# A change to a kernel

A Trainium2 kernel in Tile for eight cores. Each change is traced through the code before it is run; then its result is given, and at the end why.

## The inputs

From the reference program:

~~~python
D_MODEL = 1024
BATCH = 1
SEQ = 1024
DEPTH = 1
CHUNK = 64
EPS = 1e-6
D_MIX = D_MODEL
SB_HEADS = 8
SB_HEAD_DIM = 64
SB_WIDTH = SB_HEADS * SB_HEAD_DIM
SB_QBLOCK = 128
GDN_HEADS = 4
GDN_HEAD_DIM = 128
GDN_WIDTH = GDN_HEADS * GDN_HEAD_DIM
CONV_WIDTH = 4
SB_QKV_COLS = 3 * SB_WIDTH
GDN_QKV_COLS = 3 * GDN_WIDTH
GDN_GATE_COLS = GDN_WIDTH
IN_COLS = SB_QKV_COLS + GDN_QKV_COLS + GDN_GATE_COLS + 2 * GDN_HEADS
PEER_HEADS = 8
N_KEYS = 128
N_EXPERTS = N_KEYS * N_KEYS
PEER_TOPK = 16
PEER_QDIM = 256
PEER_HALF = PEER_QDIM // 2
PEER_TOKEN_BLOCK = 128
kernel_name = "hybrid_sbattn_gdn_peer_layer"
_drawn_inputs = setup_float32
def setup_float32(seed: int = 0) -> dict:
    key = jax.random.key(0)
    ks = jax.random.split(key, 18)
    f32 = jnp.float32
    nrm = lambda k, shape, sc: jax.random.normal(k, shape, f32) * sc
    dt = jnp.exp(jax.random.uniform(ks[8], (DEPTH, GDN_HEADS), f32, np.log(1e-3), np.log(1e-1)))
    return {
        "x": jax.random.normal(ks[0], (BATCH, SEQ, D_MODEL), f32),
        "norm1_w": 1.0 + nrm(ks[1], (DEPTH, D_MODEL), 0.02),
        "w_in": nrm(ks[2], (DEPTH, D_MODEL, IN_COLS), D_MODEL ** -0.5),
        "sb_q_norm_w": 1.0 + nrm(ks[3], (DEPTH, SB_HEAD_DIM), 0.02),
        "sb_k_norm_w": 1.0 + nrm(ks[4], (DEPTH, SB_HEAD_DIM), 0.02),
        "sb_out_norm_w": 1.0 + nrm(ks[5], (DEPTH, SB_WIDTH), 0.02),
        "gdn_conv_w": nrm(ks[6], (DEPTH, CONV_WIDTH, GDN_QKV_COLS), CONV_WIDTH ** -0.5),
        "gdn_a_log": jnp.log(jax.random.uniform(ks[7], (DEPTH, GDN_HEADS), f32, 1.0, 16.0)),
        "gdn_dt_bias": dt + jnp.log(-jnp.expm1(-dt)),
        "gdn_out_norm_w": 1.0 + nrm(ks[9], (DEPTH, GDN_HEAD_DIM), 0.02),
        "w_out": nrm(ks[10], (DEPTH, D_MIX, D_MODEL), D_MIX ** -0.5),
        "norm2_w": 1.0 + nrm(ks[11], (DEPTH, D_MODEL), 0.02),
        "peer_w_q": nrm(ks[12], (DEPTH, D_MODEL, PEER_HEADS * PEER_QDIM), D_MODEL ** -0.5),
        "peer_sub_keys_1": nrm(ks[13], (DEPTH, PEER_HEADS, N_KEYS, PEER_HALF), PEER_HALF ** -0.5),
        "peer_sub_keys_2": nrm(ks[14], (DEPTH, PEER_HEADS, N_KEYS, PEER_HALF), PEER_HALF ** -0.5),
        "peer_u": nrm(ks[15], (DEPTH, N_EXPERTS, D_MODEL), D_MODEL ** -0.5),
        "peer_v": nrm(ks[16], (DEPTH, N_EXPERTS, D_MODEL), PEER_TOPK ** -0.5),
    }
def setup_float32(seed=0):
    import zlib
    import numpy as np
    out = dict(_drawn_inputs(seed))
    spreads = {}
    factors = {'sb_q_norm_w': 5.4,
     'sb_k_norm_w': 6.286,
     'sb_out_norm_w': 10.346,
     'gdn_out_norm_w': 15.937,
     'norm2_w': 13.164}
    for name, (base, spread) in spreads.items():
        noise = np.random.default_rng([zlib.crc32(name.encode()), seed]).standard_normal(out[name].shape)
        drawn = base * np.exp(spread * noise) if base else spread * noise
        out[name] = __import__('jax').numpy.asarray(drawn.astype(out[name].dtype))
    for name, factor in factors.items():
        out[name] = (out[name] * factor).astype(out[name].dtype)
    return out
def setup_inputs():
    return {k: jnp.asarray(v).astype(jnp.bfloat16) for k, v in setup_float32(0).items()}
~~~

## The kernel

This version passes the check below. Parts that the changes do not touch are left out, as marked.

~~~python
from contextlib import ExitStack
import ml_dtypes
import numpy as np
import concourse.bass as bass
from concourse import mybir
from concourse.kernels.custom_comms.mesh import (
    tile_mesh_allgather_device,
    tile_mesh_alltoall_device,
    tile_mesh_reducescatter_device,
)
F32 = mybir.dt.float32
F16 = mybir.dt.float16
BF = mybir.dt.bfloat16
U32 = mybir.dt.uint32
AF = mybir.ActivationFunctionType
ALU = mybir.AluOpType
AX = mybir.AxisListType
EPS = 1e-6
GROUPS = [list(range(8))]
DBG = None
def input_shard_spec():
    all8 = ("core_a", "core_b", "hbm")
    return {
        "peer_u": (None, all8, None),
        "peer_v": (None, all8, None),
        "gdn_a_log": (None, ("core_a", "core_b")),
        "gdn_dt_bias": (None, ("core_a", "core_b")),
    }
def _consts():
    i = np.arange(128)
    p, f = i[:, None], i[None, :]
    c16 = [np.eye(128)]
# ... lines 33 to 55 stand in the diff
def bc_last(ap, n):
    return ap.unsqueeze(2).to_broadcast([ap.shape[0], ap.shape[1], n])
def kernel(tc, ins, outs):
    nc = tc.nc
    PE, ACT, DVE, POOL, SP = nc.tensor, nc.scalar, nc.vector, nc.gpsimd, nc.sync
    out = outs[0][0]
    pid = nc.partition_id()
    x = ins["x"][0]
    w_in = ins["w_in"][0]
    PS = bass.MemoryType.PSUM
    es = ExitStack()
    base = es.enter_context(tc.tile_pool(name="base", bufs=1))
    c16n, cbfn, c32n = _consts()
    c16 = base.tile([128, c16n.shape[1]], F16, name="c16")
    cbf = base.tile([128, cbfn.shape[1]], BF, name="cbf")
# ... lines 71 to 80 stand in the diff
    DVE.memset(lnq[:], float(np.log(128.0**-0.5)))
    one = base.tile([128, 1], F32, name="one")
    DVE.memset(one[:], 1.0)
    mhalf = base.tile([128, 16], F32, name="mhalf")
    DVE.memset(mhalf[:], -0.5)
    wfull = base.tile([128, 8, 128], F32, name="wfull")
    xown = base.tile([128, 1024], BF, name="xown")
    osend = base.tile([128, 8, 128], F32, name="osend")
    n2w = base.tile([128, 1024], BF, name="n2w")
    pid2 = pid // 2
    wv = w_in.rearrange("(k p) c -> p k c", p=128)
    right0 = ExitStack()
    UTp = right0.enter_context(tc.tile_pool(name="utp", bufs=1, side="right", reuse_waits="tile"))
    UT = UTp.tile([128, 8, 2048], BF, name="UT")
    right = ExitStack()
    A = right.enter_context(tc.tile_pool(name="ra", bufs=1, side="right"))
    pa = ExitStack()
    G = pa.enter_context(tc.tile_pool(name="g", bufs=1))
    US = pa.enter_context(tc.tile_pool(name="us", bufs=4))
    W16 = A.tile([128, 8, 520], F16, name="W16")
    wraw = W16[:].bitcast(BF)
    wg16 = A.tile([128, 8, 512], F16, name="wg16")
    wgraw = wg16[:].bitcast(BF)
# ... lines 104 to 140 stand in the diff
    PO = ps1.enter_context(tc.tile_pool(name="po", bufs=1, space=PS))
    def pjt(*shape):
        t = PJ.tile([128, 512], F32, name="pj")
        if len(shape) == 2:
            return t[:, 0 : shape[0] * shape[1]].rearrange("p (a b) -> p a b", a=shape[0])
        return t[:, 0 : shape[0]] if shape else t[:]
    ss1 = base.tile([128, 1], F32, name="ss1")
    rs1 = base.tile([128, 1], F32, name="rs1")
    xn = A.tile([128, 1024], F16, name="xn")
    hTo = A.tile([128, 8, 128], F16, name="hTo")
    hA = A.tile([128, 8, 8, 128], F16, name="hA")
    man = ExitStack()
    man.enter_context(tc.manual_schedule(engines={mybir.EngineType.Activation}))
    ACT.activation(osend[:].rearrange("p a b -> p (a b)"), xown[:], AF.Square, scale=1.0 / 32, accum_out=ss1[:])
    POOL.tensor_scalar(rs1[:], ss1[:], EPS, None, op0=ALU.add)
    POOL.tensor_tensor(rs1[:], rs1[:], mhalf[:, 0:1], op=ALU.pow)
    DVE.tensor_scalar(xn[:], xown[:], rs1[:, 0:1], None, op0=ALU.mult)
    pt = PT.tile([128, 8, 128], F16, name="pt")
    for k in range(8):
        PE.transpose(pt[:, k, :], xn[:, k * 128 : (k + 1) * 128], id16)
    DVE.tensor_copy(hTo[:], pt[:])
    tile_mesh_allgather_device(
        tc,
        hA[:].rearrange("p r k t -> p r (k t)"),
        hTo[:].rearrange("p k t -> p (k t)"),
# ... lines 166 to 176 stand in the diff
        for k in range(8):
            PE.transpose(ptu[:, k, :], ur[:, k * 128 : k * 128 + 128], idbf)
# ... lines 179 to 226 stand in the diff
        pj = pjt(4, 128)
        for b in range(4):
            for k in range(8):
                PE.matmul(pj[:, b, 0:72], hA[:, hf * 4 + b, k, :], W16[:, k, 448:520], start=k == 0, stop=k == 7)
        DVE.tensor_copy(ab[:, hf * 4 : hf * 4 + 4, :], pj[:, :, 64:72])
        DVE.tensor_copy(vnat[:, hf * 4 : hf * 4 + 4, :], pj[:, :, 0:64])
    W4 = pa.enter_context(tc.tile_pool(name="w4", bufs=1))
    g = G.tile([128, 8], F32, name="gg")
    beta = G.tile([128, 8], F32, name="beta")
    ya = G.tile([128, 8], F32, name="ya")
    t1 = G.tile([128, 8], F32, name="t1")
    t2 = G.tile([128, 8], F32, name="t2")
    nA = G.tile([128, 1], F32, name="nA")
    bcol = G.tile([128, 8], F32, name="bcol")
    ACT.preload_act_table_set("natural_log_exp_and_others")
    ACT.activation(nA[:], adtf[:, 0:1], AF.Exp)
    DVE.tensor_scalar(ya[:].unsqueeze(2), ab[:, :, bass.ds(pid2, 1)], adtf[:, 1:2], None, op0=ALU.add)
    DVE.tensor_copy(bcol[:].unsqueeze(2), ab[:, :, bass.ds(pid2 + 4, 1)])
    ACT.activation(t1[:], ya[:], AF.Abs)
    ACT.activation(t1[:], t1[:], AF.Exp, scale=-1.0)
    ACT.activation(t1[:], t1[:], AF.Ln, bias=one[:])
    DVE.tensor_scalar(t2[:], ya[:], 0.0, None, op0=ALU.max)
    DVE.tensor_tensor(t1[:], t1[:], t2[:], op=ALU.add)
    DVE.tensor_scalar(g[:], t1[:], nA[:, 0:1], -1.0, op0=ALU.mult, op1=ALU.mult)
    ACT.activation(bcol[:], bcol[:], AF.Exp, scale=-1.0)
    DVE.tensor_scalar(bcol[:], bcol[:], 1.0, None, op0=ALU.add)
    DVE.reciprocal(beta[:], bcol[:])
    GT = W4.tile([128, 8, 128], F32, name="GT", tag="gt")
    DVE.tensor_tensor(GT[:], bc_mid(tri32, 8), bc_last(g[:], 128), op=ALU.mult)
# ... lines 256 to 262 stand in the diff
    PE.matmul(pgc, tri32, g[:], start=True, stop=True)
    DVE.tensor_copy(Gc[:], pgc)
    expG = G.tile([128, 8], F32, name="expG")
    egl = G.tile([128, 8], F32, name="egl")
    eGL = G.tile([128, 8], F32, name="eGL")
    ACT.activation(expG[:], Gc[:], AF.Exp)
    ACT.activation(egl[:], Gbc[:, :, 127], AF.Exp)
    DVE.tensor_tensor(eGL[:], Gbc[:, :, 127], Gc[:], op=ALU.subtract)
    ACT.activation(eGL[:], eGL[:], AF.Exp)
    d1 = W4.tile([128, 8, 128], F32, name="d1", tag="gt")
# ... lines 273 to 280 stand in the diff
    POOL.tensor_tensor(E[:], E[:], bc_last(beta[:], 128), op=ALU.mult)
    def proj(c0, c1, hf):
        m = c1 - c0
        pj = pjt()
        for k in range(8):
            PE.matmul(pj[0:m, :], W16[:, k, c0:c1], hA[:, hf * 4 : hf * 4 + 4, k, :], start=k == 0, stop=k == 7)
# ... lines 287 to 350 stand in the diff
        h4 = slice(hf * 4, hf * 4 + 4)
        pkk = pjt(4, 128)
        for c in range(4):
            cs = slice((hf * 4 + c) * 128, (hf * 4 + c) * 128 + 128)
            PE.matmul(pkk[:, c, :], gq[:, 1, cs], gq[:, 1, cs], start=True, stop=True)
        DVE.tensor_tensor(AA[:, h4, :], pkk[:], E[:, h4, :], op=ALU.mult)
        pkq = pjt(4, 128)
        for c in range(4):
            cs = slice((hf * 4 + c) * 128, (hf * 4 + c) * 128 + 128)
            PE.matmul(pkq[:, c, :], gq[:, 1, cs], gq[:, 0, cs], start=True, stop=True)
        DVE.tensor_tensor(iT[:, h4, :], pkq[:], ET[:, h4, :], op=ALU.mult)
    rw = G.tile([128, 8, 192], F16, name="rw")
    kd = G.tile([128, 8, 128], F16, name="kd")
    bg = G.tile([128, 8], F32, name="bg")
    DVE.tensor_tensor(bg[:], beta[:], expG[:], op=ALU.mult)
    ptk = PT.tile([128, 8, 128], F16, name="pt")
    for c in range(8):
        PE.transpose(ptk[:, c, :], gq[:, 1, c * 128 : c * 128 + 128], id16)
    DVE.tensor_tensor(rw[:, :, 64:192], ptk[:], bc_last(bg[:], 128), op=ALU.mult)
    DVE.tensor_tensor(kd[:], ptk[:], bc_last(eGL[:], 128), op=ALU.mult)
    ptv = PT.tile([128, 8, 64], F16, name="pt")
    for c in range(8):
        PE.transpose(ptv[:, c, :], vs[:, c * 128 : c * 128 + 128], id16[0:64, 0:64])
    DVE.tensor_tensor(rw[:, :, 0:64], ptv[:], bc_last(beta[:], 64), op=ALU.mult)
    SB = pa.enter_context(tc.tile_pool(name="sb", bufs=2))
    def sb_a(i):
        L = 128 * (i + 1)
        s = SB.tile([128, 1025], F32, name="s")
        POOL.memset(s[:, L : L + 1], 1.0)
        for c0 in range(0, L, 512):
            n = min(512, L - c0)
            pz = pjt()
            PE.matmul(pz[:, 0:n], qT[:, 0, i * 128 : i * 128 + 128], qT[:, 1, c0 : c0 + n], start=True, stop=True)
            ACT.activation(s[:, c0 : c0 + n], pz[:, 0:n], AF.Sigmoid, scale=-0.125)
# ... lines 385 to 391 stand in the diff
        ptw = PT.tile([128, 8, 128], F16, name="pt")
        for kb in range(i + 1):
            PE.transpose(ptw[:, kb, :], w[:, kb * 128 : kb * 128 + 128], id16)
        wT = SB.tile([128, 8, 128], F16, name="wT")
        DVE.tensor_copy(wT[:, 0 : i + 1, :], ptw[:, 0 : i + 1, :])
        po = pjt()
        for kb in range(i + 1):
            PE.matmul(po[:, 0:64], wT[:, kb, :], vnat[:, kb, :], start=kb == 0, stop=kb == i)
        DVE.tensor_copy(osend[:, i, 0:64], po[:, 0:64])
    TU = pa.enter_context(tc.tile_pool(name="tu", bufs=2))
# ... lines 402 to 408 stand in the diff
            def uu(c):
                return id16 if l == 0 else Um[hf][:, c, :]
            def tt_(c):
                return id16 if l == 0 else Tm[hf][:, c, :]
            p1 = pjt(4, 128)
            for c in range(4):
                PE.matmul(p1[:, c, :], AA[:, hf * 4 + c, :], uu(c), start=True, stop=True)
            P1 = TU.tile([128, 4, 128], F16, name=f"P1{hf}")
            DVE.tensor_tensor(P1[:], p1, bc_mid(lmask[l], 4), op=ALU.mult)
            pu = pjt(4, 128)
            for c in range(4):
                PE.matmul(pu[:, c, :], id16, uu(c), start=True, stop=False)
                PE.matmul(pu[:, c, :], tt_(c), P1[:, c, :], start=False, stop=True)
            nU = TU.tile([128, 4, 128], F16, name=f"nU{hf}")
            ACT.copy(nU[:], pu)
            if l < 6:
                pt_ = pjt(4, 128)
                for c in range(4):
                    PE.matmul(pt_[:, c, :], P1[:, c, :], tt_(c), start=True, stop=True)
                nT = TU.tile([128, 4, 128], F16, name=f"nT{hf}")
                DVE.tensor_tensor(nT[:], pt_, bc_mid(id16, 4) if l == 0 else Tm[hf][:], op=ALU.add)
                Tm[hf] = nT
# ... lines 431 to 440 stand in the diff
        for c in range(2):
            cc = c2 * 2 + c
            PE.matmul(pw[:, c, :], Um[cc // 4][:, cc % 4, :], rw[:, cc, :], start=True, stop=True)
        ACT.copy(uw[:, c2 * 2 : c2 * 2 + 2, :], pw)
    MT = G.tile([128, 8, 128], F16, name="MT")
    RT = G.tile([128, 8, 128], F16, name="RT")
    for hf in range(2):
        pm = pjt(4, 128)
# ... lines 449 to 457 stand in the diff
            PE.matmul(pr[:, c, :], uw[:, cc, 64:192], iT[:, cc, :], start=True, stop=True)
        DVE.tensor_tensor(RT[:, hf * 4 : hf * 4 + 4, :], qdT[:, hf * 4 : hf * 4 + 4, :], pr[:], op=ALU.subtract)
    S16 = G.tile([128, 8, 64], F16, name="S16")
    pS = PO.tile([128, 8, 64], F32, name="pS")
    for c in range(7):
        PE.matmul(pS[:, c, :], kd[:, c, :], uw[:, c, 0:64], start=c == 0, stop=False, skip_group_check=True)
    for c in range(7):
        if c > 0:
            PE.matmul(pS[:, c, :], MT[:, c, :], S16[:, c - 1, :], start=False, stop=c == 6, skip_group_check=True)
        DVE.tensor_copy(S16[:, c, :], pS[:, c, :])
    pgo = pjt(8, 64)
    for c in range(8):
        PE.matmul(pgo[:, c, :], iT[:, c, :], uw[:, c, 0:64], start=True, stop=c == 0)
# ... lines 471 to 477 stand in the diff
    wqp = right.enter_context(tc.tile_pool(name="wqp", bufs=1, side="right", reuse_waits="tile"))
    wq = wqp.tile([128, 8, 2048], BF, name="wq")
    keysT = wqp.tile([128, 16, 128], BF, name="keysT")
    wout = wqp.tile([128, 8, 1024], BF, name="wout")
    wov = ins["w_out"][0]
    wqv = ins["peer_w_q"][0].rearrange("(k p) c -> p k c", p=128)
    SP.dma_start(out=wout[0:64, :, :], in_=wov[0:512, :].rearrange("(r p) d -> p r d", p=64))
    SP.dma_start(out=wout[64:128, :, :], in_=wov[512:1024, :].rearrange("(r p) d -> p r d", p=64))
    for k in range(0, 8, 2):
        SP.dma_start(out=wq[:, k : k + 2, :], in_=wqv[:, k : k + 2, :])
    for hh, nm in enumerate(["peer_sub_keys_1", "peer_sub_keys_2"]):
        kr = US.tile([128, 8, 128], BF, name="kraw", tag="ur")
        SP.dma_start(out=kr[:], in_=ins[nm][0].rearrange("h k d -> k h d"))
        ptu = PT.tile([128, 8, 128], BF, name="pt")
# ... lines 492 to 498 stand in the diff
    POOL.tensor_scalar(nss[:], nss[:], 1.0 / 64, EPS, op0=ALU.mult, op1=ALU.add)
# ... lines 500 to 515 stand in the diff
    P3 = ps3.enter_context(tc.tile_pool(name="p3", bufs=2, space=PS))
    P3c = ps3.enter_context(tc.tile_pool(name="p3c", bufs=2, space=PS))
    P3b = ps3.enter_context(tc.tile_pool(name="p3b", bufs=1, space=PS))
    msq = DP.tile([128, 8, 64], F32, name="msq")
    mss = DP.tile([128, 8], F32, name="mss")
    gss = DP.tile([128, 8], F32, name="gss")
    mix = DP.tile([128, 8, 128], F16, name="mix")
    DVE.tensor_tensor(msq[:], mixr[:, :, 64:128], mixr[:, :, 64:128], op=ALU.mult)
    DVE.tensor_reduce(mss[:], msq[:], axis=AX.X, op=ALU.add)
    DVE.tensor_tensor(
        gss[:].rearrange("p (a b) -> p a b", b=2),
        mss[:, 0::2].unsqueeze(2).to_broadcast([128, 4, 2]),
        mss[:, 1::2].unsqueeze(2).to_broadcast([128, 4, 2]),
        op=ALU.add,
    )
    POOL.tensor_scalar(gss[:], gss[:], 1.0 / 128, EPS, op0=ALU.mult, op1=ALU.add)
    POOL.tensor_tensor(gss[:], gss[:], mhalf[:, 0:8], op=ALU.pow)
# ... lines 533 to 559 left out
    tile_mesh_allgather_device(
# ... lines 561 to 564 left out
        replica_groups=GROUPS,
# ... lines 566 to 571 left out
    for hf in range(2):
# ... lines 573 to 578 left out
    for c4 in range(4):
        pq = P3.tile([128, 4, 128], F32, name="px")
        for c in range(4):
            cc = c4 * 4 + c
# ... lines 583 to 585 left out
    pscs = []
    for c4 in range(4):
        psc = P3c.tile([128, 4, 128], F32, name="psc")
        for c in range(4):
            PE.matmul(psc[:, c, :], qq[:, c4 * 4 + c, :], keysT[:, c4 * 4 + c, :], start=True, stop=True)
        pscs.append(psc)
    v16 = DP.tile([128, 16, 16], F32, name="v16")
    i16 = DP.tile([128, 16, 16], U32, name="i16")
    TK = D.enter_context(tc.tile_pool(name="tk", bufs=2))
    for hh in range(16):
        rep = TK.tile([128, 128], F32, name="rep")
        DVE.max(v16[:, hh, 0:8], pscs[hh // 4][:, hh % 4, :])
        DVE.match_replace(rep[:], v16[:, hh, 0:8], pscs[hh // 4][:, hh % 4, :], -3e38)
        DVE.max(v16[:, hh, 8:16], rep[:])
        DVE.max_index(i16[:, hh, 0:8], v16[:, hh, 0:8], pscs[hh // 4][:, hh % 4, :])
        DVE.max_index(i16[:, hh, 8:16], v16[:, hh, 8:16], rep[:])
# ... lines 602 to 649 stand in the diff
    DVE.tensor_copy(geT[:], pge[:])
    D.close()
    ps3.close()
    right.close()
    R2 = right0.enter_context(tc.tile_pool(name="r2", bufs=1, side="right", reuse_waits="tile"))
    V = R2.tile([128, 16, 1024], BF, name="V")
    vv = ins["peer_v"][0].rearrange("(e p) d -> p e d", p=128)
    for e in range(0, 16, 4):
        SP.dma_start(out=V[:, e : e + 4, :], in_=vv[:, e : e + 4, :])
    Gs = [R2.tile([128, 8, 16, 64], BF, name="Gs0")]
    Gr = [None, None]
    F = es.enter_context(tc.tile_pool(name="f", bufs=2, reuse_waits="tile"))
    PGG = es.enter_context(tc.tile_pool(name="pgb", bufs=2, space=PS))
# ... lines 663 to 681 stand in the diff
            Gs[0][:].rearrange("q s k t -> q s (k t)"),
            replica_groups=GROUPS,
        )
        for e in range(16):
            pu = PU.tile([128, 8, 64], F32, name="pu")
            for k in range(8):
                PE.matmul(
                    pu[:], UT[:, k, e * 128 : e * 128 + 128], hnA[:, :, k, p * 64 : p * 64 + 64], start=k == 0, stop=k == 7
                )
            ACT.activation(act[:, e, p], pu[:], AF.Gelu_apprx_tanh)
        for e in range(16):
            DVE.tensor_tensor(act[:, e, p], act[:, e, p], Gr[p][:, :, e, :], op=ALU.mult)
    for p in range(2):
        for m2 in range(2):
            part = F.tile([128, 2, 1024], BF, name="part")
            for mi in range(2):
# ... lines 698 to 713 left out
            tile_mesh_reducescatter_device(
# ... lines 715 to 718 left out
                replica_groups=GROUPS,
# ... lines 720 to 732 left out
~~~

## The check

Each version is built for the chip and then run in the instruction-level simulator with its race detector on. The run must end, and the outputs must be finite and agree with the reference within bounds. A version can fail by a data race, a semaphore race, a deadlock, NaN or inf, wrong values, a read of memory that it has not written, or a refusal by the build. The simulator fills memory that was never written with NaN and refuses most reads of bytes that still belong to an earlier tile. Tile gives a tile its slot at its first write; tiles of one tag take their slots in the order in which the code first writes them, while other ready work may be reordered; a deadlock over slots is found when the kernel is built. The race detector takes semaphore waits and drains, with what follows from them, as order. Queue order serves between TensorE's matmuls and transposes, except in the row-tile case below; on another engine it does not order a compute instruction's write after an earlier compute instruction's read, whatever the distance. It also counts as data races, when nothing orders them, two engines on one PSUM bank and 32-partition quadrant, reads included; two matmuls from different row tiles of one tiling mode into one bank and quadrant; and two Pool instructions in which different Q7 cores both read or both write the same 16 partitions, the cores being counted from each operand's start partition. A wait on an engine's compute instruction covers its earlier compute instructions. Most reads of SBUF or PSUM bytes last written under another tensor's name are refused, padding included.

## Change 1, to the kernel above

~~~diff
--- before.py
+++ after.py
@@ -33,23 +33,10 @@
     for l in range(7):
         up = ((f >> l) == (p >> l) + 1) & ((f >> (l + 1)) == (p >> (l + 1)))
         c16.append(-up.astype(np.float32))
-    m = np.zeros((128, 1024))
-    m[:, 896:] = f >= p
-    c16.append(m)
+    c16.append(f >= p)
     c16 = np.concatenate(c16, axis=1).astype(np.float16)
-    cbf = np.concatenate([np.eye(128), np.ones((128, 128)), np.broadcast_to(f, (128, 128))], axis=1)
-    cbf = cbf.astype(ml_dtypes.bfloat16)
-    c32 = np.concatenate(
-        [
-            np.eye(128),
-            np.ones((128, 128)),
-            (p <= f).astype(np.float32),
-            np.where(f < p, 0.0, -1e30),
-            np.where(f >= p, 0.0, -1e30),
-            np.broadcast_to(np.arange(16)[None, :], (128, 16)),
-        ],
-        axis=1,
-    ).astype(np.float32)
+    cbf = np.concatenate([np.eye(128), np.broadcast_to(f, (128, 128))], axis=1).astype(ml_dtypes.bfloat16)
+    c32 = np.concatenate([np.eye(128), (p <= f).astype(np.float32)], axis=1).astype(np.float32)
     return c16, cbf, c32
 def bc_mid(ap, n):
     return ap.unsqueeze(1).to_broadcast([ap.shape[0], n, ap.shape[1]])
@@ -71,10 +58,23 @@
     c32 = base.tile([128, c32n.shape[1]], F32, name="c32")
     id16 = c16[:, 0:128]
     lmask = [c16[:, 128 + 128 * l : 256 + 128 * l] for l in range(7)]
-    sbmask = c16[:, 1024:2048]
-    idbf, onesbf, iotabf = cbf[:, 0:128], cbf[:, 128:256], cbf[:, 256:384]
-    id32, ones32, tri32 = c32[:, 0:128], c32[:, 128:256], c32[:, 256:384]
-    negl, negu, iota16 = c32[:, 384:512], c32[:, 512:640], c32[:, 640:656]
+    sbmask = base.tile([128, 1024], F16, name="sbmask")
+    POOL.memset(sbmask[:, 0:896], 0.0)
+    POOL.tensor_copy(sbmask[:, 896:1024], c16[:, 1024:1152])
+    idbf, iotabf = cbf[:, 0:128], cbf[:, 128:256]
+    id32, tri32 = c32[:, 0:128], c32[:, 128:256]
+    ones32 = base.tile([128, 128], F32, name="ones32")
+    POOL.memset(ones32[:], 1.0)
+    onesbf = base.tile([128, 128], BF, name="onesbf")
+    POOL.memset(onesbf[:], 1.0)
+    bdones = base.tile([128, 128], BF, name="bdones")
+    POOL.memset(bdones[:], 0.0)
+    POOL.memset(bdones[0:64, 0:64], 1.0)
+    POOL.memset(bdones[64:128, 64:128], 1.0)
+    negl = base.tile([128, 128], F32, name="negl")
+    negu = base.tile([128, 128], F32, name="negu")
+    POOL.tensor_scalar(negl[:], tri32, -1e30, None, op0=ALU.mult)
+    POOL.tensor_scalar(negu[:], tri32, 1e30, -1e30, op0=ALU.mult, op1=ALU.add)
     epst = base.tile([128, 1], F32, name="epst")
     DVE.memset(epst[:], EPS)
     lnq = base.tile([128, 1], F32, name="lnq")
@@ -104,37 +104,41 @@
     n1 = base.tile([128, 8], F32, name="n1")
     n1b = base.tile([128, 8], BF, name="n1b")
     adt = base.tile([128, 2], BF, name="adt")
-    sbqk = base.tile([64, 2], BF, name="sbqk")
+    sbqk = base.tile([128, 1], BF, name="sbqk")
     convw = base.tile([128, 3, 4], BF, name="convw")
     gow = base.tile([128, 128], BF, name="gow")
     sbow = A.tile([128, 512], BF, name="sbow")
     SP.dma_start(out=xown[:], in_=x[bass.ds(pid * 128, 128), :])
-    ACT.dma_start(out=c16[:], in_=nc.inline_tensor(c16n, name="c16n")[:, :])
-    ACT.dma_start(out=n1b[:], in_=ins["norm1_w"][0].rearrange("(k p) -> p k", p=128))
-    ACT.dma_start(out=cbf[:], in_=nc.inline_tensor(cbfn, name="cbfn")[:, :])
-    SP.dma_start(out=wraw[:, :, 512:520], in_=wv[:, :, 3584:3592])
+    SP.dma_start(out=c16[:, 0:128], in_=nc.inline_tensor(c16n[:, 0:128], name="c16a")[:, :])
+    SP.dma_start(out=n1b[:], in_=ins["norm1_w"][0].rearrange("(k p) -> p k", p=128))
     for o, n, off in [
         (448, 64, pid * 64 + 1024),
+        (512, 8, 3584),
+        (320, 128, pid2 * 128 + 2048),
+        (192, 128, pid2 * 128 + 1536),
         (0, 64, pid * 64),
-        (64, 64, pid * 64 + 2560),
-        (192, 128, pid2 * 128 + 1536),
-        (320, 128, pid2 * 128 + 2048),
-        (128, 64, pid * 64 + 512),
+        (64, 64, pid * 64 + 512),
+        (128, 64, pid * 64 + 2560),
     ]:
         SP.dma_start(out=wraw[:, :, o : o + n], in_=wv[:, :, bass.ds(off, n)])
-    SP.dma_start(out=wgraw[:, :, :], in_=wv[:, :, 3072:3584])
-    ACT.dma_start(out=c32[:], in_=nc.inline_tensor(c32n, name="c32n")[:, :])
-    ACT.dma_start(out=adt[:, 0:1], in_=ins["gdn_a_log"][0:1, 0:1].partition_broadcast(128))
-    ACT.dma_start(out=adt[:, 1:2], in_=ins["gdn_dt_bias"][0:1, 0:1].partition_broadcast(128))
+    SP.dma_start(out=cbf[:], in_=nc.inline_tensor(cbfn, name="cbfn")[:, :])
+    uv = ins["peer_u"][0].rearrange("(e p) d -> p e d", p=128)
+    urs = {}
+    def u_load(e):
+        urs[e] = US.tile([128, 1024], BF, name="ur", tag="ur")
+        SP.dma_start(out=urs[e][:], in_=uv[:, e, :])
+    SP.dma_start(out=c32[:], in_=nc.inline_tensor(c32n, name="c32n")[:, :])
+    SP.dma_start(out=adt[:, 0:1], in_=ins["gdn_a_log"][0:1, 0:1].partition_broadcast(128))
+    SP.dma_start(out=adt[:, 1:2], in_=ins["gdn_dt_bias"][0:1, 0:1].partition_broadcast(128))
     cw = ins["gdn_conv_w"][0]
-    ACT.dma_start(out=convw[:, 0, :], in_=cw[:, bass.ds(pid2 * 128, 128)].rearrange("j c -> c j"))
-    ACT.dma_start(out=convw[:, 1, :], in_=cw[:, bass.ds(pid2 * 128 + 512, 128)].rearrange("j c -> c j"))
-    ACT.dma_start(out=convw[64:128, 2, :], in_=cw[:, bass.ds(pid * 64 + 1024, 64)].rearrange("j c -> c j"))
-    ACT.dma_start(out=sbqk[:, 0:1], in_=ins["sb_q_norm_w"][0].unsqueeze(1))
-    ACT.dma_start(out=sbqk[:, 1:2], in_=ins["sb_k_norm_w"][0].unsqueeze(1))
-    ACT.dma_start(out=gow[:], in_=ins["gdn_out_norm_w"][0:1, :].partition_broadcast(128))
-    ACT.dma_start(out=sbow[:], in_=ins["sb_out_norm_w"][0:1, :].partition_broadcast(128))
-    ACT.dma_start(out=n2w[:], in_=ins["norm2_w"][0:1, :].partition_broadcast(128))
+    SP.dma_start(out=convw[:, 1, :], in_=cw[:, bass.ds(pid2 * 128 + 512, 128)].rearrange("j c -> c j"))
+    SP.dma_start(out=convw[:, 0, :], in_=cw[:, bass.ds(pid2 * 128, 128)].rearrange("j c -> c j"))
+    SP.dma_start(out=convw[0:64, 2, :], in_=cw[:, bass.ds(pid * 64 + 1024, 64)].rearrange("j c -> c j"))
+    for e in range(4):
+        u_load(e)
+    SP.dma_start(out=c16[:, 128:], in_=nc.inline_tensor(c16n[:, 128:].copy(), name="c16b")[:, :])
+    SP.dma_start(out=sbqk[0:64, 0:1], in_=ins["sb_q_norm_w"][0].unsqueeze(1))
+    SP.dma_start(out=sbqk[64:128, 0:1], in_=ins["sb_k_norm_w"][0].unsqueeze(1))
     ps1 = ExitStack()
     PT = ps1.enter_context(tc.tile_pool(name="pt", bufs=2, space=PS))
     PJ = ps1.enter_context(tc.tile_pool(name="pj", bufs=5, space=PS))
@@ -166,11 +170,6 @@
         "R p f -> S p R f",
         replica_groups=GROUPS,
     )
-    uv = ins["peer_u"][0].rearrange("(e p) d -> p e d", p=128)
-    urs = {}
-    def u_load(e):
-        urs[e] = US.tile([128, 1024], BF, name="ur", tag="ur")
-        SP.dma_start(out=urs[e][:], in_=uv[:, e, :])
     def u_block(e):
         ur = urs.pop(e)
         ptu = PT.tile([128, 8, 128], BF, name="pt")
@@ -179,48 +178,34 @@
         ACT.copy(UT[:, :, e * 128 : e * 128 + 128], ptu[:])
         if e + 4 < 16:
             u_load(e + 4)
-    for e in range(4):
-        u_load(e)
     DVE.tensor_copy(n1[:], n1b[:])
+    for c0, c1 in [(448, 520), (320, 448), (192, 320), (0, 192)]:
+        for k in range(8):
+            DVE.tensor_scalar(W16[:, k, c0:c1], wraw[:, k, c0:c1], n1[:, k : k + 1], None, op0=ALU.mult)
     adtf = base.tile([128, 2], F32, name="adtf")
     DVE.tensor_copy(adtf[:], adt[:])
-    for k in range(8):
-        DVE.tensor_scalar(W16[:, k, :], wraw[:, k, :], n1[:, k : k + 1], None, op0=ALU.mult)
-    for k in range(8):
-        DVE.tensor_scalar(wg16[:, k, :], wgraw[:, k, :], n1[:, k : k + 1], None, op0=ALU.mult)
-    sbqkf = base.tile([64, 2], F32, name="sbqkf")
-    DVE.tensor_copy(sbqkf[:], sbqk[:])
     convf = base.tile([128, 3, 4], F32, name="convf")
     DVE.tensor_copy(convf[:, 0:2, :], convw[:, 0:2, :])
-    DVE.tensor_copy(convf[64:128, 2, :], convw[64:128, 2, :])
+    DVE.tensor_copy(convf[0:64, 2, :], convw[0:64, 2, :])
     dgs = []
     for w_ in range(3):
         dg = A.tile([128, 4, 128], BF, name=f"dg{w_}")
-        r0 = 64 if w_ == 2 else 0
+        m = 64 if w_ == 2 else 128
         for j in range(4):
-            DVE.tensor_scalar(dg[r0:128, j, :], idbf[r0:128, :], convf[r0:128, w_, j : j + 1], None, op0=ALU.mult)
+            DVE.tensor_scalar(dg[0:m, j, :], idbf[0:m, :], convf[0:m, w_, j : j + 1], None, op0=ALU.mult)
         dgs.append(dg)
-    for e in range(3):
+    sbqkf = base.tile([128, 1], F32, name="sbqkf")
+    DVE.tensor_copy(sbqkf[:], sbqk[:])
+    for e in range(8):
         u_block(e)
-    pg = pjt()
-    for k in range(8):
-        PE.matmul(pg, hTo[:, k, :], wg16[:, k, :], start=k == 0, stop=k == 7)
-    sg = A.tile([128, 512], F32, name="sg")
-    ACT.activation(sg[:], pg, AF.Silu)
-    POOL.tensor_tensor(
-        wfull[:, :, 64:128].rearrange("p (h r) d -> p h r d", r=2),
-        sg[:].rearrange("p (h r d) -> p h r d", h=4, r=2),
-        gow[:].rearrange("p (r d) -> p r d", r=2).unsqueeze(1).to_broadcast([128, 4, 2, 64]),
-        op=ALU.mult,
-    )
-    POOL.tensor_copy(wfull[:, :, 0:64], sbow[:].rearrange("p (r d) -> p r d", r=8))
-    for e in range(3, 6):
-        u_block(e)
-    qkraw = A.tile([64, 2, 1024], F32, name="qkraw")
+    SP.dma_start(out=wgraw[:, :, :], in_=wv[:, :, 3072:3584])
+    SP.dma_start(out=gow[:], in_=ins["gdn_out_norm_w"][0:1, :].partition_broadcast(128))
+    SP.dma_start(out=sbow[:], in_=ins["sb_out_norm_w"][0:1, :].partition_broadcast(128))
+    SP.dma_start(out=n2w[:], in_=ins["norm2_w"][0:1, :].partition_broadcast(128))
+    qkraw = A.tile([128, 1024], F32, name="qkraw")
     raws = [A.tile([128, 1027], F16, name=f"raw{i}") for i in range(3)]
     for i in range(3):
-        r0 = 64 if i == 2 else 0
-        POOL.memset(raws[i][r0:128, 0:3], 0.0)
+        POOL.memset(raws[i][:, 0:3], 0.0)
     vnat = G.tile([128, 8, 64], F16, name="vnat")
     ab = G.tile([128, 8, 8], F32, name="ab")
     for hf in range(2):
@@ -256,7 +241,7 @@
     Gbc = W4.tile([128, 8, 128], F32, name="Gbc")
     for hf in range(2):
         pgg = pjt(4, 128)
-        PE.matmul(pgg, ones32, GT[:, hf * 4 : hf * 4 + 4, :], start=True, stop=True)
+        PE.matmul(pgg, ones32[:], GT[:, hf * 4 : hf * 4 + 4, :], start=True, stop=True)
         ACT.copy(Gbc[:, hf * 4 : hf * 4 + 4, :], pgg)
     Gc = G.tile([128, 8], F32, name="Gc")
     pgc = pjt(8)
@@ -273,8 +258,8 @@
     E = W4.tile([128, 8, 128], F32, name="E")
     ET = d1
     POOL.tensor_tensor(d1[:], bc_last(Gc[:], 128), Gbc[:], op=ALU.subtract)
-    DVE.tensor_tensor(E[:], d1[:], bc_mid(negl, 8), op=ALU.add)
-    POOL.tensor_tensor(ET[:], bc_mid(negu, 8), d1[:], op=ALU.subtract)
+    DVE.tensor_tensor(E[:], d1[:], bc_mid(negl[:], 8), op=ALU.add)
+    POOL.tensor_tensor(ET[:], bc_mid(negu[:], 8), d1[:], op=ALU.subtract)
     ACT.activation(E[:], E[:], AF.Exp)
     ACT.activation(ET[:], ET[:], AF.Exp)
     ACT.activation(Gbc[:], Gbc[:], AF.Exp)
@@ -287,64 +272,88 @@
         return pj
     def hs_(hf):
         return slice(hf * 512, hf * 512 + 512)
-    for hf in range(2):
-        pj = proj(0, 128, hf)
-        DVE.tensor_copy(raws[2][64:128, 3 + hf * 512 : 515 + hf * 512], pj[64:128, :])
-        ACT.copy(qkraw[:, 0, hs_(hf)], pj[0:64, :])
-    for hf in range(2):
-        DVE.tensor_copy(raws[1][:, 3 + hf * 512 : 515 + hf * 512], proj(320, 448, hf))
-    for hf in range(2):
-        DVE.tensor_copy(raws[0][:, 3 + hf * 512 : 515 + hf * 512], proj(192, 320, hf))
+    def rsl(hf):
+        return slice(3 + hf * 512, 515 + hf * 512)
+    N = pa.enter_context(tc.tile_pool(name="n", bufs=2))
     qs = W4.tile([128, 1024], F32, name="qs")
     ks = W4.tile([128, 1024], F32, name="ks")
     vs = G.tile([64, 1024], F16, name="vs")
     qT = G.tile([64, 2, 1024], F16, name="qT")
     gq = G.tile([128, 2, 1024], F16, name="gq")
-    for i, dst in [(2, vs), (1, ks), (0, qs)]:
+    sqs = {}
+    def conv(i, hf):
+        m = 64 if i == 2 else 128
+        pj = pjt()
+        for j in range(4):
+            PE.matmul(
+                pj[0:m, :],
+                dgs[i][0:m, j, 0:m],
+                raws[i][0:m, hf * 512 + j : hf * 512 + j + 512],
+                start=j == 0,
+                stop=j == 3,
+            )
+        return pj
+    def conv_silu(i, dst):
         for hf in range(2):
-            r0, m = (64, 64) if i == 2 else (0, 128)
-            pj = pjt()
-            for j in range(4):
-                PE.matmul(
-                    pj[0:m, :],
-                    dgs[i][r0:128, j, r0:128],
-                    raws[i][r0:128, hf * 512 + j : hf * 512 + j + 512],
-                    start=j == 0,
-                    stop=j == 3,
-                )
-            ACT.activation(dst[:, hs_(hf)], pj[0:m, :], AF.Silu)
-    for hf in range(2):
-        pj = proj(128, 192, hf)
-        DVE.tensor_copy(qkraw[:, 1, hs_(hf)], pj[0:64, :])
+            ACT.activation(dst[:, hs_(hf)], conv(i, hf), AF.Silu)
+            sqs[i, hf] = N.tile([128, 512], BF, name="sqq", tag="sqq", bufs=4)
+            DVE.tensor_tensor(sqs[i, hf][:], dst[:, hs_(hf)], dst[:, hs_(hf)], op=ALU.mult)
+    def rnorm(sq, ones, bias, scale):
+        pj = pjt()
+        PE.matmul(pj, ones[:], sq[:], start=True, stop=True)
+        rr = N.tile([128, 512], F32, name="rr", tag="rr")
+        ACT.activation(rr[:], pj, AF.Ln, bias=epst[:], scale=scale)
+        ACT.activation(rr[:], rr[:], AF.Exp, scale=-0.5, bias=bias)
+        return rr
+    for hf in range(2):
+        ACT.copy(raws[1][:, rsl(hf)], proj(320, 448, hf))
+    for hf in range(2):
+        ACT.copy(raws[0][:, rsl(hf)], proj(192, 320, hf))
+    conv_silu(1, ks)
+    conv_silu(0, qs)
+    for k in range(8):
+        DVE.tensor_scalar(wg16[:, k, :], wgraw[:, k, :], n1[:, k : k + 1], None, op0=ALU.mult)
+    pg = pjt()
+    for k in range(8):
+        PE.matmul(pg, hTo[:, k, :], wg16[:, k, :], start=k == 0, stop=k == 7)
+    sg = A.tile([128, 512], F32, name="sg")
+    ACT.activation(sg[:], pg, AF.Silu)
     ACT.preload_act_table_set("natural_log_exp_and_others")
-    N = pa.enter_context(tc.tile_pool(name="n", bufs=2))
-    for i, src in [(1, ks), (0, qs)]:
-        for hf in range(2):
-            sqq = N.tile([128, 512], BF, name="sqq2", tag="sqq")
-            POOL.tensor_tensor(sqq[:], src[:, hs_(hf)], src[:, hs_(hf)], op=ALU.mult)
-            pj = pjt()
-            PE.matmul(pj, onesbf, sqq[:], start=True, stop=True)
-            rr = N.tile([128, 512], F32, name="rr2", tag="rr")
-            ACT.activation(rr[:], pj, AF.Ln, bias=epst[:])
-            if i == 0:
-                ACT.activation(rr[:], rr[:], AF.Exp, scale=-0.5, bias=lnq[:])
-            else:
-                ACT.activation(rr[:], rr[:], AF.Exp, scale=-0.5)
-            DVE.tensor_tensor(gq[:, i, hs_(hf)], src[:, hs_(hf)], rr[:], op=ALU.mult)
-    for i in range(2):
-        for hf in range(2):
-            sqq = N.tile([64, 512], BF, name="sqq", tag="sqq")
-            DVE.tensor_tensor(sqq[:], qkraw[:, i, hs_(hf)], qkraw[:, i, hs_(hf)], op=ALU.mult)
-            pj = pjt()
-            PE.matmul(pj[0:64, :], onesbf[0:64, 0:64], sqq[:], start=True, stop=True)
-            rr = N.tile([64, 512], F32, name="rr", tag="rr")
-            ACT.activation(rr[:], pj[0:64, :], AF.Ln, bias=epst[0:64], scale=1.0 / 64)
-            ACT.activation(rr[:], rr[:], AF.Exp, scale=-0.5)
+    for hf in range(2):
+        rr = rnorm(sqs[1, hf], onesbf, 0.0, 1.0)
+        DVE.tensor_tensor(gq[:, 1, hs_(hf)], ks[:, hs_(hf)], rr[:], op=ALU.mult)
+    for hf in range(2):
+        DVE.tensor_copy(qkraw[:, hs_(hf)], proj(0, 128, hf))
+    for hf in range(2):
+        rr = rnorm(sqs[0, hf], onesbf, lnq[:], 1.0)
+        DVE.tensor_tensor(gq[:, 0, hs_(hf)], qs[:, hs_(hf)], rr[:], op=ALU.mult)
+    for hf in range(2):
+        ACT.copy(raws[2][0:64, rsl(hf)], proj(128, 192, hf)[0:64, :])
+    for hf in range(2):
+        sqq = N.tile([128, 512], BF, name="sqq", tag="sqq", bufs=4)
+        DVE.tensor_tensor(sqq[:], qkraw[:, hs_(hf)], qkraw[:, hs_(hf)], op=ALU.mult)
+        rr = rnorm(sqq, bdones, 0.0, 1.0 / 64)
+        for i in range(2):
+            ps_ = slice(i * 64, i * 64 + 64)
             DVE.scalar_tensor_tensor(
-                qT[:, i, hs_(hf)], qkraw[:, i, hs_(hf)], sbqkf[:, i : i + 1], rr[:], op0=ALU.mult, op1=ALU.mult
+                qT[:, i, hs_(hf)], qkraw[ps_, hs_(hf)], sbqkf[ps_, 0:1], rr[ps_, :], op0=ALU.mult, op1=ALU.mult
             )
+    for hf in range(2):
+        pj = conv(2, hf)
+        sv = N.tile([64, 512], F32, name="sv", tag="rr")
+        ACT.activation(sv[:], pj[0:64, :], AF.Sigmoid)
+        DVE.tensor_tensor(vs[:, hs_(hf)], pj[0:64, :], sv[:], op=ALU.mult)
+    POOL.tensor_tensor(
+        wfull[:, :, 64:128].rearrange("p (h r) d -> p h r d", r=2),
+        sg[:].rearrange("p (h r d) -> p h r d", h=4, r=2),
+        gow[:].rearrange("p (r d) -> p r d", r=2).unsqueeze(1).to_broadcast([128, 4, 2, 64]),
+        op=ALU.mult,
+    )
+    POOL.tensor_copy(wfull[:, :, 0:64], sbow[:].rearrange("p (r d) -> p r d", r=8))
     qdT = G.tile([128, 8, 128], F16, name="qdT")
     POOL.tensor_tensor(qdT[:], gq[:, 0, :].rearrange("p (c i) -> p c i", c=8), Gbc[:], op=ALU.mult)
+    IE = G.tile([128, 8, 128], F16, name="IE")
+    POOL.tensor_tensor(IE[:], bc_mid(id32, 8), bc_last(egl[:], 128), op=ALU.mult)
     AA = G.tile([128, 8, 128], F16, name="AA")
     iT = G.tile([128, 8, 128], F16, name="iT")
     for hf in range(2):
@@ -385,7 +394,7 @@
         DVE.tensor_tensor_scan(
             s[:, 0:L][:, ::-1], s[:, 0:L][:, ::-1], sbmask[:, 1024 - L : 1024][:, ::-1], 1.0, op0=ALU.mult, op1=ALU.max
         )
-        w = SB.tile([128, 1024], F16, name="w")
+        w = SB.tile([128, 1024], F16, name="w", bufs=3)
         POOL.tensor_tensor(w[:, 0:L], s[:, 1 : L + 1], s[:, 0:L], op=ALU.subtract)
         return w
     def sb_b(i, w):
@@ -402,7 +411,6 @@
     Tm = [None, None]
     Um = [None, None]
     sbw = {0: sb_a(0)}
-    sb_b(0, sbw[0])
     for l in range(7):
         for hf in range(2):
             h4 = slice(hf * 4, hf * 4 + 4)
@@ -431,10 +439,9 @@
             Um[hf] = nU
         sbw[l + 1] = sb_a(l + 1)
         if l:
-            sb_b(l, sbw[l])
-        if l < 5:
-            u_block(6 + 2 * l)
-            u_block(7 + 2 * l)
+            sb_b(l - 1, sbw[l - 1])
+        if l in (0, 2, 4, 6):
+            u_block(8 + l // 2)
     uw = G.tile([128, 8, 192], F16, name="uw")
     for c2 in range(4):
         pw = pjt(2, 192)
@@ -449,9 +456,7 @@
         for c in range(4):
             cc = hf * 4 + c
             PE.matmul(pm[:, c, :], uw[:, cc, 64:192], kd[:, cc, :], start=True, stop=True)
-        for c in range(4):
-            cc = hf * 4 + c
-            DVE.scalar_tensor_tensor(MT[:, cc, :], id32, egl[:, cc : cc + 1], pm[:, c, :], op0=ALU.mult, op1=ALU.subtract)
+        DVE.tensor_tensor(MT[:, hf * 4 : hf * 4 + 4, :], IE[:, hf * 4 : hf * 4 + 4, :], pm, op=ALU.subtract)
         pr = pjt(4, 128)
         for c in range(4):
             cc = hf * 4 + c
@@ -471,7 +476,10 @@
         if c > 0:
             PE.matmul(pgo[:, c, :], RT[:, c, :], S16[:, c - 1, :], start=False, stop=True)
     DVE.tensor_copy(osend[:, :, 64:128], pgo)
-    sb_b(7, sbw[7])
+    for i in range(6, 8):
+        sb_b(i, sbw[i])
+    for e in range(12, 16):
+        u_block(e)
     man.close()
     right.close()
     right = ExitStack()
@@ -492,7 +500,7 @@
         for h in range(8):
             PE.transpose(ptu[:, h, :], kr[:, h, :], idbf)
         ACT.copy(keysT[:].rearrange("p (h u) k -> p h u k", u=2)[:, :, hh, :], ptu[:])
-    nsq = base.tile([128, 8, 64], F32, name="nsq")
+    nsq = N.tile([128, 8, 64], F32, name="nsq", tag="rr")
     nss = base.tile([128, 8], F32, name="nss")
     DVE.tensor_tensor(nsq[:], osend[:, :, 0:64], osend[:, :, 0:64], op=ALU.mult)
     DVE.tensor_reduce(nss[:], nsq[:], axis=AX.X, op=ALU.add)
@@ -500,16 +508,16 @@
     POOL.tensor_tensor(nss[:], nss[:], mhalf[:, 0:8], op=ALU.pow)
     DVE.tensor_tensor(osend[:, :, 0:64], osend[:, :, 0:64], bc_last(nss[:], 64), op=ALU.mult)
     ps1.close()
-    mixr = base.tile([128, 8, 128], F32, name="mixr")
-    tile_mesh_alltoall_device(tc, mixr[:], osend[:], replica_groups=GROUPS)
     pa.close()
     C = es.enter_context(tc.tile_pool(name="c", bufs=1, reuse_waits="tile"))
     act = C.tile([128, 16, 2, 8, 64], BF, name="act")
     hnA = C.tile([128, 8, 8, 128], F16, name="hnA")
-    geT = C.tile([128, 3, 128], F32, name="geT")
+    geT = C.tile([128, 3, 128], BF, name="geT")
     x2s = C.tile([128, 2, 4, 128], F32, name="x2s")
     D = ExitStack()
     DP = D.enter_context(tc.tile_pool(name="d", bufs=1, reuse_waits="tile"))
+    mixr = DP.tile([128, 8, 128], F32, name="mixr")
+    tile_mesh_alltoall_device(tc, mixr[:], osend[:], replica_groups=GROUPS)
     x2 = DP.tile([128, 1024], F32, name="x2")
     PU = es.enter_context(tc.tile_pool(name="pu", bufs=3, space=PS))
     ps3 = ExitStack()
@@ -602,48 +610,63 @@
     i16f = DP.tile([128, 8, 2, 16], BF, name="i16f")
     DVE.tensor_copy(i16f[:].rearrange("p h u i -> p (h u) i"), i16[:])
     vh = v16[:].rearrange("p (h u) i -> p h u i", u=2)
-    cand = DP.tile([128, 8, 256], F32, name="cand")
-    for h in range(8):
+    cand = DP.tile([128, 8, 64], F32, name="cand")
+    for i0, ni, nj, o in [(0, 1, 16, 0), (1, 1, 8, 16), (2, 2, 8, 24), (4, 4, 4, 40), (8, 8, 1, 56)]:
         DVE.tensor_tensor(
-            cand[:, h, :].rearrange("p (i j) -> p i j", i=16),
-            bc_last(vh[:, h, 0, :], 16),
-            bc_mid(vh[:, h, 1, :], 16),
+            cand[:, :, o : o + ni * nj].rearrange("p h (i j) -> p h i j", i=ni),
+            vh[:, :, 0, i0 : i0 + ni].unsqueeze(3).to_broadcast([128, 8, ni, nj]),
+            vh[:, :, 1, 0:nj].unsqueeze(2).to_broadcast([128, 8, ni, nj]),
             op=ALU.add,
         )
     bst = DP.tile([128, 8, 16], F32, name="bst")
     cix = DP.tile([128, 8, 16], U32, name="cix")
     for h in range(8):
-        rep = TK.tile([128, 256], F32, name="rep2")
+        rep = TK.tile([128, 64], F32, name="rep2")
         DVE.max(bst[:, h, 0:8], cand[:, h, :])
         DVE.match_replace(rep[:], bst[:, h, 0:8], cand[:, h, :], -3e38)
         DVE.max(bst[:, h, 8:16], rep[:])
         DVE.max_index(cix[:, h, 0:8], bst[:, h, 0:8], cand[:, h, :])
         DVE.max_index(cix[:, h, 8:16], bst[:, h, 8:16], rep[:])
     ge = DP.tile([128, 3, 8, 16], F32, name="ge")
+    gz = DP.tile([128, 8], F32, name="gz")
     DVE.tensor_tensor(ge[:, 2], bst[:], bc_last(bst[:, :, 0], 16), op=ALU.subtract)
     ACT.activation(ge[:, 2], ge[:, 2], AF.Exp)
-    gz = DP.tile([128, 8], F32, name="gz")
-    DVE.tensor_reduce(gz[:], ge[:, 2], axis=AX.X, op=ALU.add)
-    DVE.reciprocal(gz[:], gz[:])
-    DVE.tensor_tensor(ge[:, 2], ge[:, 2], bc_last(gz[:], 16), op=ALU.mult)
-    cpt = DP.tile([128, 2, 8, 16], U32, name="cpt")
-    DVE.tensor_scalar(cpt[:, 0], cix[:], 4, None, op0=ALU.logical_shift_right)
-    DVE.tensor_scalar(cpt[:, 1], cix[:], 15, None, op0=ALU.bitwise_and)
+    cx = cix[:].rearrange("p h r -> p (h r)")
+    cu = DP.tile([128, 4, 128], U32, name="cu")
+    cf = DP.tile([128, 3, 128], F32, name="cf")
+    cp = DP.tile([128, 2, 128], BF, name="cp")
+    DVE.tensor_scalar(cu[:, 0], cx, 3, None, op0=ALU.logical_shift_right)
+    DVE.tensor_scalar(cu[:, 1], cx, 2, None, op0=ALU.logical_shift_right)
+    DVE.tensor_scalar(cu[:, 2], cx, 7, None, op0=ALU.bitwise_and)
+    DVE.tensor_scalar(cu[:, 3], cx, 3, None, op0=ALU.bitwise_and)
+    DVE.tensor_copy(cf[:, 2], cx)
+    DVE.tensor_scalar(cf[:, 0], cu[:, 0], -1.0, 0.0, op0=ALU.add, op1=ALU.max)
+    DVE.tensor_scalar(cf[:, 1], cu[:, 1], -6.0, None, op0=ALU.add)
+    DVE.tensor_tensor(cf[:, 0], cf[:, 0], cf[:, 1], op=ALU.max)
+    DVE.scalar_tensor_tensor(cp[:, 0], cf[:, 2], -48.0, cf[:, 0], op0=ALU.add, op1=ALU.max)
+    DVE.tensor_scalar(cf[:, 0], cf[:, 2], 56.0, None, op0=ALU.is_lt)
+    DVE.tensor_tensor(cf[:, 0], cf[:, 0], cu[:, 3], op=ALU.mult)
+    DVE.tensor_tensor(cf[:, 1], cu[:, 2], cu[:, 3], op=ALU.subtract)
+    DVE.scalar_tensor_tensor(cf[:, 1], cf[:, 2], 40.0, cf[:, 1], op0=ALU.is_lt, op1=ALU.mult)
+    DVE.tensor_tensor(cf[:, 0], cf[:, 0], cf[:, 1], op=ALU.add)
+    DVE.tensor_tensor(cf[:, 1], cf[:, 2], cu[:, 2], op=ALU.subtract)
+    DVE.scalar_tensor_tensor(cf[:, 1], cf[:, 2], 16.0, cf[:, 1], op0=ALU.is_lt, op1=ALU.mult)
+    DVE.tensor_tensor(cp[:, 1], cf[:, 0], cf[:, 1], op=ALU.add)
     for u in range(2):
         eq = TK.tile([128, 128, 16], BF, name="eq")
-        DVE.tensor_tensor(
-            eq[:],
-            bc_last(cpt[:, u].rearrange("p h r -> p (h r)"), 16),
-            bc_mid(iota16, 128),
-            op=ALU.is_equal,
-        )
+        DVE.tensor_tensor(eq[:], bc_last(cp[:, u], 16), bc_mid(iotabf[:, 0:16], 128), op=ALU.is_equal)
         DVE.tensor_tensor(
             eq[:].rearrange("p (h r) i -> p h r i", h=8),
             eq[:].rearrange("p (h r) i -> p h r i", h=8),
             i16f[:, :, u, :].unsqueeze(2).to_broadcast([128, 8, 16, 16]),
             op=ALU.mult,
         )
-        DVE.tensor_reduce(ge[:, u].rearrange("p h r -> p (h r)"), eq[:], axis=AX.X, op=ALU.add)
+        for n in (8, 4, 2):
+            DVE.tensor_tensor(eq[:, :, 0:n], eq[:, :, 0:n], eq[:, :, n : 2 * n], op=ALU.add)
+        DVE.tensor_tensor(ge[:, u].rearrange("p h r -> p (h r)"), eq[:, :, 0], eq[:, :, 1], op=ALU.add)
+    DVE.tensor_reduce(gz[:], ge[:, 2], axis=AX.X, op=ALU.add)
+    DVE.reciprocal(gz[:], gz[:])
+    DVE.tensor_tensor(ge[:, 2], ge[:, 2], bc_last(gz[:], 16), op=ALU.mult)
     pge = P3b.tile([128, 3, 128], F32, name="pge", tag="pm")
     for u in range(3):
         PE.transpose(pge[:, u, :], ge[:, u].rearrange("p h r -> p (h r)"), id32)
@@ -663,19 +686,19 @@
     PV = es.enter_context(tc.tile_pool(name="pv", bufs=3, space=PS))
     for p in range(2):
         Gr[p] = R2.tile([128, 8, 16, 64], BF, name="Gr", tag="Gr")
-        for t4 in range(16):
-            O1 = F.tile([128, 4, 128], BF, name="O1")
-            O2 = F.tile([128, 4, 128], BF, name="O2")
-            pgb = PGG.tile([128, 4, 128], F32, name="pgb")
-            for t in range(4):
-                tt = p * 64 + t4 * 4 + t
-                DVE.tensor_scalar(O1[:, t, :], iotabf, geT[:, 0, tt : tt + 1], geT[:, 2, tt : tt + 1], op0=ALU.is_equal, op1=ALU.mult)
-                DVE.tensor_scalar(O2[:, t, :], iotabf, geT[:, 1, tt : tt + 1], None, op0=ALU.is_equal)
-                PE.matmul(pgb[:, t, :], O2[:, t, :], O1[:, t, :], start=True, stop=True)
-            ACT.copy(
-                Gs[0][:, :, :, t4 * 4 : t4 * 4 + 4],
-                pgb[:].rearrange("q t (s k) -> q s k t", s=8),
-            )
+        for t8 in range(8):
+            O = F.tile([128, 2, 8, 128], BF, name="O")
+            O1 = F.tile([128, 8, 128], BF, name="O1")
+            ts = slice(p * 64 + t8 * 8, p * 64 + t8 * 8 + 8)
+            for u in range(2):
+                DVE.tensor_tensor(O[:, u], bc_mid(iotabf, 8), bc_last(geT[:, u, ts], 128), op=ALU.is_equal)
+            POOL.tensor_tensor(O1[:], O[:, 0], bc_last(geT[:, 2, ts], 128), op=ALU.mult)
+            for t2 in range(2):
+                pgb = PGG.tile([128, 4, 128], F32, name="pgb")
+                for t in range(4):
+                    PE.matmul(pgb[:, t, :], O[:, 1, t2 * 4 + t, :], O1[:, t2 * 4 + t, :], start=True, stop=True)
+                t0 = t8 * 8 + t2 * 4
+                ACT.copy(Gs[0][:, :, :, t0 : t0 + 4], pgb[:].rearrange("q t (s k) -> q s k t", s=8))
         tile_mesh_alltoall_device(
             tc,
             Gr[p][:].rearrange("q r k t -> q r (k t)"),
~~~

### Trace

1. The hunks in order.
 - `_consts`: c16 becomes 1024+128 = 1152 columns, cbf 256, c32 256.
 - Constant tiles: `sbmask`, `ones32`, `onesbf`, `bdones`, `negl`, `negu` become tiles in `base`, filled by Pool; two of the fills read c16 and c32.
 - Loads: the ACT DMAs move to SP and are reordered; c16 is loaded in two parts; `sbqk` is [128,1]; `u_load` is defined earlier.
 - Prologue: W16 is scaled by column group; `dg` and `convf` move to partitions 0:64; `u_block` runs for 0..7.
 - `ones32[:]`, `negl[:]`, `negu[:]` get slices.
 - Projections: new `conv`, `rnorm`, tags sqq (4) and rr (2), Sigmoid in place of Silu, `IE`.
 - sb: w gets 3 slots, and `sb_b` lags by two.
 - `MT` comes from `IE`; the tail runs `sb_b(6)`, `sb_b(7)`, `u_block(12..15)`.
 - `nsq` moves to tag rr, `mixr` to DP, `geT` to BF.
 - PEER: 64 candidates, decoded by arithmetic; the one-hots are built in batches of 8.

2. W16 layout. The groups sit at 0, 64, 128, 192, 320, 448 and 512, with widths 64, 64, 64, 128, 128, 64 and 8. They tile 0..520. Columns 64:128 now hold k (offset 512) and 128:192 hold conv v (2560). `proj(0,128)` gives q on partitions 0:64 and k on 64:128 for `qkraw`, and `proj(128,192)` gives v on 0:64. This agrees with `sbqk[64:128]` for k and `convw[0:64, 2]`. The scaling loop covers 448:520, 320:448, 192:320 and 0:192, which is every column.

3. Who writes c16 and c32 before their first read? The order in the new code is as follows. `c16 = base.tile(...)`, `cbf = base.tile(...)`, `c32 = base.tile(...)` only name tiles. Then come
 `POOL.memset(sbmask[:, 0:896], 0.0)` and
 `POOL.tensor_copy(sbmask[:, 896:1024], c16[:, 1024:1152])`.
 After these stand the memsets, then
 `POOL.tensor_scalar(negl[:], tri32, -1e30, None, op0=ALU.mult)` and the one for `negu`, where tri32 is `c32[:, 128:256]`. The printed lines from there to the load hunk are memsets of epst, lnq, one, mhalf, tile names and pools; none writes c16 or c32. The loads come later: `SP.dma_start(out=c16[:, 0:128], ...)`, `SP.dma_start(out=c32[:], ...)`, and last `SP.dma_start(out=c16[:, 128:], ...)`.

4. Can the scheduler put the loads first? Tile takes its dependencies from the order in which instructions are traced. When the copy is traced, c16[:, 1024:1152] has no earlier writer, so no read-after-write edge exists. The later DMA into the same bytes is then a write after a read: it has to wait for the copy. The edge therefore holds the order the wrong way round on every schedule. The copy reads 128 columns, 256 bytes a partition, that nothing has written; the `negl` and `negu` operations read 512 bytes a partition of c32 in the same state. A tile's slot is given at its first write, and the first access here is a read, so not even the slot is settled at that point. In the earlier version sbmask, negl and negu were views, read only after the loads had been traced; that is why the reads moved. This is a certain fault.

5. What would follow if the bytes were readable? The fill is NaN, so negl would be NaN times -1e30, which spreads into E and AA. The check refuses an unwritten read before that value reaches an output.

6. `bdones`. A memset of all 128 partitions is followed by memsets on 0:64 and on 64:128. By the check's counting, core 4 writes partitions 64..79 in the first and core 0 writes them in the third. The pair needs a completion wait, and the Trainium skill's GPSIMD page says consecutive Pool instructions are not a barrier between Q7 cores. Tile records the write after write; whether it turns that into a wait on the same engine is not shown by the printed lines. A possible race remains, later on Pool than the copy in step 3.

7. The ur ring has 4 slots: loads 0..3, and block e loads e+4 after its transposes. Blocks 0..7 bring in 4..11, blocks 8..11 (l = 0, 2, 4, 6) bring in 12..15, and the tail consumes 12..15. Every `urs.pop(e)` finds its entry, and kraw takes the same tag only afterwards. The ring closes.

8. The w slots. At l=1 `sb_a(2)` makes the third w while w0 and w1 live, and `sb_b(0)` then frees w0. At l=2 `sb_a(3)` takes that slot. At l=6 `sb_a(7)` runs with w5 and w6 live, then `sb_b(5)`; the tail ends w6 and w7. Three slots suffice.

9. The sqq tag with 4 slots. `conv_silu(1)` and `conv_silu(0)` fill all four. The fifth comes after `rnorm(sqs[1, hf])` and `rnorm(sqs[0, hf])` have read the earlier ones. Tag rr has 2 slots; each rr or sv is consumed in its own trip. No cycle shows.

10. Operands. `qT[:, i, ...]` on partitions 0:64 takes all inputs from `ps_`, so for i=1 qkraw, the scalar sbqkf and rr all start at partition 64. The warning about two SBUF inputs in different quadrants does not apply. `DVE.tensor_tensor(vs, pj, sv)` has one PSUM input, as does the MT subtraction. Pool's new operations touch SBUF only. `mixr` is now written in DP, after `pa.close()`, from `osend` in base, and read in D.

11. Candidate decoding. The blocks are i=0 (0..15), i=1 (16..23), i=2,3 (24..39), i=4..7 (40..55), i=8..15 (56..63). They contain every pair with (i+1)(j+1) ≤ 16. For x=20: max(2-1, 5-6, 20-48) = 1, and j = 0+4+0 = 4, correct. For x=39: i = max(3, 3, -9) = 3, j = 3+4 = 7. For x=55: i = max(5, 7, 7) = 7, j = 3. For x=63: i = max(6, 9, 15) = 15, j = 0. For x=15: i=0, j = 3+4+8 = 15. The decode holds, and small integers are exact in BF. `geT` in BF holds key indices up to 127 exactly and rounds only the gate.

12. Weighing. The first fault met is the Pool copy of `c16[:, 1024:1152]`, traced before any write of c16, with the c32 reads beside it. It holds on every schedule, since the load is ordered after the read. The `bdones` overlap is only possible and comes later. A refusal while the build looks for a slot of c16 is a less likely form of the same fault. The forecast is a read of memory never written.

Verdict before the run: it reads memory that it has not written, or goes out of bounds (chance of passing: 4 in 100).

### Result

The version read memory that it had not written, or went out of bounds.

~~~text
concourse.bass_interp.WorkerFailure: Worker process crashed during simulation: 1 (exit code 1), 2 (exit code 1), 3 (exit code 1), 4 (exit code 1), 5 (exit code 1), 8 (exit code 1)
Worker 1 raised RuntimeError: Attempt to read data for sbuf tensor c16_104 (id: 6) accessed memory that's uninitialized
(The other workers' errors are in this exception's `raised`, and on stderr.)
~~~

## Trying a fix

Steps 3 and 4 found this: worker 1's refusal on c16_104 is the Pool copy of c16[:, 1024:1152]. The three reads of c16 and c32 must follow their loads. Step 6's overlapping bdones fills also become disjoint DVE memsets.

~~~diff
--- before.py
+++ after.py
@@ -61,5 +61,4 @@
     sbmask = base.tile([128, 1024], F16, name="sbmask")
     POOL.memset(sbmask[:, 0:896], 0.0)
-    POOL.tensor_copy(sbmask[:, 896:1024], c16[:, 1024:1152])
     idbf, iotabf = cbf[:, 0:128], cbf[:, 128:256]
     id32, tri32 = c32[:, 0:128], c32[:, 128:256]
@@ -69,11 +68,10 @@
     POOL.memset(onesbf[:], 1.0)
     bdones = base.tile([128, 128], BF, name="bdones")
-    POOL.memset(bdones[:], 0.0)
-    POOL.memset(bdones[0:64, 0:64], 1.0)
-    POOL.memset(bdones[64:128, 64:128], 1.0)
+    DVE.memset(bdones[0:64, 64:128], 0.0)
+    DVE.memset(bdones[64:128, 0:64], 0.0)
+    DVE.memset(bdones[0:64, 0:64], 1.0)
+    DVE.memset(bdones[64:128, 64:128], 1.0)
     negl = base.tile([128, 128], F32, name="negl")
     negu = base.tile([128, 128], F32, name="negu")
-    POOL.tensor_scalar(negl[:], tri32, -1e30, None, op0=ALU.mult)
-    POOL.tensor_scalar(negu[:], tri32, 1e30, -1e30, op0=ALU.mult, op1=ALU.add)
     epst = base.tile([128, 1], F32, name="epst")
     DVE.memset(epst[:], EPS)
@@ -207,4 +205,7 @@
     for i in range(3):
         POOL.memset(raws[i][:, 0:3], 0.0)
+    POOL.tensor_scalar(negl[:], tri32, -1e30, None, op0=ALU.mult)
+    POOL.tensor_scalar(negu[:], tri32, 1e30, -1e30, op0=ALU.mult, op1=ALU.add)
+    POOL.tensor_copy(sbmask[:, 896:1024], c16[:, 1024:1152])
     vnat = G.tile([128, 8, 64], F16, name="vnat")
     ab = G.tile([128, 8, 8], F32, name="ab")
~~~

The three operations are now traced after both loads and before E, ET and the scan use their results, so each has a writer to wait for. No tile is added, and the four bdones quarters cover it without overlap. The first fault stopped the run early, so the moved receive buffer mixr, the reordered slots or the candidate arithmetic may still hide a second fault; the trace found those sound. Chance of passing: 77 in 100.

The patched version passed the check.

The run confirms that reading c16 and c32 after their loads closes the refusal; the patched version was not run on a chip. The moves cure the fault. The `bdones` hunk was not tested alone, so the pass does not show that it was needed. It gives up Pool as the engine of those fills, while the change's new tiles and load order stay.

## Why change 1 failed

Tile builds its dependencies from the order in which instructions are written, as the code's order and the refusal show: a read waits for no write traced after it. Before the change `sbmask`, `negl` and `negu` were views of the loaded tiles, so their first readers stood after the loads.

A chip would be harmed too: nothing orders the loads before the reads, so `negl`, `negu` and the last 128 columns of `sbmask` would be built from whatever SBUF held (not run).

The trace in hindsight. Steps 3 and 4 decided it, and both hold. Step 5 leaves the NaN path unreached, which the refusal bears out.

One count in step 1 is false: three fills read the loaded constants, not two, namely the copy into `sbmask` from c16 and the `negl` and `negu` operations from c32. Step 3 lists all three, so the verdict is not touched.

Step 6 rested on unseen builder behaviour. The patched version replaces the overlapping `bdones` fills on Pool with disjoint ones on DVE, so the runs do not settle whether the check would have objected to them. Step 12's refusal over the slot did not occur. The pass agrees with steps 7 to 11 in the simulator.

To carry over. When a change turns views of a loaded constant tile into tiles computed from it, check that the load is written earlier in the code than the computing line, since Tile gives a read no dependency on a write traced after it.
